# A change to a kernel

A Trainium2 kernel in raw Bass. Each change is traced through the code before it is run; then its result is given, and at the end why.

## The inputs

From the reference program:

~~~python
D_MODEL = 1024
BATCH = 1
SEQ = 1024
DEPTH = 1
DEC_BATCH = 8
DEC_SEQ = 4
PAST_LEN = 4096
PAGE_SIZE = 128
MLA_HEADS = 16
QK_NOPE = 64
QK_ROPE = 32
V_HEAD = 64
Q_LORA = 384
KV_LORA = 256
ROPE_THETA = 10000.0
Q_BLOCK = 128
ATTN_SCALE = (QK_NOPE + QK_ROPE) ** -0.5
SSM_EXPAND = 2
D_INNER = SSM_EXPAND * D_MODEL
SSM_HEADDIM = 64
SSM_HEADS = D_INNER // SSM_HEADDIM
SSM_GROUPS = 4
SSM_STATE = 128
CONV_WIDTH = 4
CONV_DIM = D_INNER + 2 * SSM_GROUPS * SSM_STATE
SSD_CHUNK = 256
D_FF = ((8 * D_MODEL // 3 + 255) // 256) * 256
ALPHA = (2.0 * DEPTH) ** 0.25
BETA = (8.0 * DEPTH) ** -0.25
IN_SPLITS = (Q_LORA, KV_LORA, QK_ROPE, D_INNER, CONV_DIM, SSM_HEADS, 2 * D_MODEL)
IN_OFFSETS = tuple(sum(IN_SPLITS[:i + 1]) for i in range(len(IN_SPLITS) - 1))
D_IN_PROJ = sum(IN_SPLITS)
kernel_name = "hybrid_mla_ssd_gated_deepnorm_step"
~~~

The reference program's inputs, by name, type and shape:

~~~text
x_prompt: float32 [1, 1024, 1024]
x_sample: float32 [8, 4, 1024]
cache_ckv: float32 [1, 320, 128, 256]
cache_kpe: float32 [1, 320, 128, 32]
state_ssm: float32 [1, 8, 32, 64, 128]
state_conv: float32 [1, 8, 3, 3072]
page_table: int32 [8, 32]
w_in: float32 [1, 1024, 7872]
b_gate: float32 [1, 2048]
q_norm_g: float32 [1, 384]
kv_norm_g: float32 [1, 256]
w_uq: float32 [1, 384, 1536]
w_ukv: float32 [1, 256, 2048]
conv_w: float32 [1, 4, 3072]
conv_b: float32 [1, 3072]
dt_bias: float32 [1, 32]
a_log: float32 [1, 32]
d_skip: float32 [1, 32]
ssm_norm_g: float32 [1, 2048]
w_branch_a: float32 [1, 1024, 1024]
w_branch_b: float32 [1, 2048, 1024]
w_out: float32 [1, 1024, 1024]
ln1_g: float32 [1, 1024]
ln1_b: float32 [1, 1024]
w_ffn_gate: float32 [1, 1024, 2816]
w_ffn_up: float32 [1, 1024, 2816]
w_ffn_down: float32 [1, 2816, 1024]
ln2_g: float32 [1, 1024]
ln2_b: float32 [1, 1024]
~~~

## The kernel

This version passes the check below. Parts that the changes do not touch are left out, as marked.

~~~python
from contextlib import ExitStack, contextmanager
import math
import numpy as np
import concourse.bass as bass
from concourse import mybir
F32 = mybir.dt.float32
F32R = mybir.dt.float32r
BF16 = mybir.dt.bfloat16
I32 = mybir.dt.int32
ALU = mybir.AluOpType
ACT = mybir.ActivationFunctionType
AX = mybir.AxisListType.X
P = 128
# ... lines 14 to 22 left out
DI, SH, SP_, SG, SN = 2048, 32, 64, 4, 128
CONV, CW = DI + 2 * SG * SN, 4
# ... lines 25 to 37 left out
        self.sem, self.n, self.loops = sem, 0, []
# ... lines 39 to 43 left out
    def adds(self, by):
        self.n += by
        return by
    def next(self, by=1):
        self.n += by
        return self.value()
# ... lines 50 to 72 left out
LEAD = 6
UNITS = {1: 6, 2: 18, 3: 74, 4: 74, 5: 74, 6: 74}
TOTAL_UNITS = 74 + 6 * 4 + 8 + 6 * (FF // 256)
def constants():
# ... lines 77 to 82 left out
    c = {"ident": np.eye(P), "ones": np.ones((P, P))}
# ... lines 84 to 91 left out
    c["after"] = np.where(at[None, :] <= at[:, None], 0.0, -1e30)
# ... lines 93 to 103 left out
    names = ["ident", "ones", "causal", "causal_s", "same_s", "after", "spread", "eighth", "batch", "newkeys", "fold"]
# ... lines 105 to 114 left out
def build(nc, a, o, stop=99, debug=None):
    sems = {}
    taken = {"yt_full0": ("x_full0", 48), "yt_full1": ("x_full1", 32), "gt_full0": ("st_full", 48),
# ... lines 118 to 133 left out
             "qk_hi": ("qn_hi", 3), "qk_lo": ("relu_ready", 36), "inv_done": ("cb_read", 36), "squares_added": ("bf_ready", 2), "tile_read": ("bt_read", 36), "uk_turned": ("norm_rooted", 2), "uk_ready": ("norm_inverted", 2), "lat_ready": ("norm_row", 6),
             "qlat_ready": ("norm_read", 6), "tok_ready": ("prod_ready", 32)}
    def sem(name):
        if name in taken:
            return sem(taken[name][0])
        if name not in sems:
            sems[name] = nc.alloc_semaphore(name)
        return sems[name]
# ... lines 142 to 153 left out
        if debug is not None and name in debug:
# ... lines 155 to 180 left out
    def const(name):
        at, n = where[name]
        return cst[:, at:at + n]
    ident, ones = const("ident"), const("ones")
    V_GATE, V_QN, V_KVN, V_SSM, V_L1G, V_L1B, V_L2G, V_L2B, V_END = 0, 16, 19, 21, 37, 45, 53, 61, 69
    ps = nc.alloc_psum_tensor("ps", [P, 8, 512], F32)
# ... lines 187 to 199 left out
    d_v = scratch("d_v", [HEADS, P, SEQ // P * VH])
    d_kr = scratch("d_kr", [ROPE, TOK])
    d_kvs = scratch("d_kvs", [KL, NS])
    d_small = scratch("d_small", [SH, TOK])
    d_y = scratch("d_y", [DI, TOK])
    d_att = scratch("d_att", [HEADS * VH, TOK])
    d_acum = scratch("d_acum", [SH, TOK])
    d_x = scratch("d_x", [D_MODEL, TOK])
    w_in = a["w_in"][0]
    w_uq, w_ukv = a["w_uq"][0], a["w_ukv"][0]
    w_a, w_b, w_o = a["w_branch_a"][0], a["w_branch_b"][0], a["w_out"][0]
    w_g, w_u, w_d = a["w_ffn_gate"][0], a["w_ffn_up"][0], a["w_ffn_down"][0]
    ar = Arena(floor)
    xst = [ar(f"xst{b}", [P, D_MODEL]) for b in range(4)]
    rows = ar("rows", [V_END, P])
    drow = ar("drow", [DI // P, 2])
    drow2 = ar("drow2", [DI // P, P])
    ar = Arena(floor)
    small = ar("small", [P, TOK])
    cq = ar("cq", [P, 3, TOK])
    ckv = ar("ckv", [P, 2, TOK])
    qn_hi, qn_lo = ar("qn_hi", [P, 3, TOK], F32R), ar("qn_lo", [P, 3, TOK], F32R)
    kn_hi, kn_lo = ar("kn_hi", [P, 2, TOK], F32R), ar("kn_lo", [P, 2, TOK], F32R)
    rope_t = ar("rope_t", [P, 2, TOK])
    sq = ar("sq", [P, 2, TOK])
    rs = ar("rs", [P, 2, TOK])
    tokst = [sq[:, b, 0:KL + ROPE] for b in range(2)]
    qh = [cq[:, 0], cq[:, 1]]
    kvh = [ckv[:, b, 0:SEQ] for b in range(2)]
    rot, qr = rs[:, 1], [rs[:, 0], ar("qr1", [P, TOK])]
    nstat, ninv = ar("nstat", [P, TOK // TS]), ar("ninv", [P, TOK // TS])
    vst = [t.rearrange("p a n -> p (a n)")[:, 0:4 * 512].rearrange("p (h a n) -> p h a n", h=4, n=VH) for t in (cq[:, 0:2], sq[:, :])]
    R2 = P
    SET_USES = 15
    VBANK = (2, 6, 5, 7)
    R0, R1 = NOPE, QH
    low = floor - 2 * 64 * (-(-KT * TOK * 4 // 64))
    HG = SH // SG
    at_conv = floor + 6 * 64 * (-(-TOK * 4 // 64))
    NCONV = CONV // P
    ar = Arena(floor)
    dt_, acs, dte, cdb = (ar(n, [P, 9, SH]) for n in ("dt_", "acs", "dte", "cdb"))
    cdp = ar("cdp", [P, DI // P, NB])
    at_z = ar.at
    dtr = ar("dtr", [SH, TOK])
    act_ = ar("act_", [SH, TOK])
    hb = ar("hb", [P, 2, SH])
    da, sp_u, sp_z, sp_w, sp_p = (ar(n, [P, 9, SH]) for n in ("da", "sp_u", "sp_z", "sp_w", "sp_p"))
    assert ar.at <= at_conv
    ar = Arena(at_conv)
    at_st = ar.at
    st = ar("st", [CW + 1 + NB * (CW - 1), CONV])
    at_cw = ar.at
    cw = ar("cw", [P, NCONV, CW + 1 + NB * (CW - 1)])
    xraw = [ar(f"xraw{b}", [P, CW - 1 + TOK]) for b in range(2)]
    xs7 = [ar(f"xs7{b}", [P, NB, CW - 1 + NT]) for b in range(2)]
    at_cv = ar.at
    cv = [ar(f"cv{b}", [P, TOK]) for b in range(2)]
    at_so = ar.at
    so = [ar(f"so{b}", [P, TOK]) for b in range(2)]
    at_ccol = ar.at
    ccol = ar("ccol", [P, NCONV, (NB + 1) * (CW - 1)])
    at_crow = ar.at
    crow = ar("crow", [(NB + 1) * (CW - 1), CONV])
    at_xo = ar.at
    xo = ar("xo", [P, 4, TOK])
    SETS, NEWS = 3, 4
    s_x, s_b, s_c, s_a = {}, {}, {}, {}
    def load_set(l, n):
        s_x[l], s_b[l], s_c[l] = ar(f"s_x{l}", [P, 4, n]), ar(f"s_b{l}", [P, n]), ar(f"s_c{l}", [P, n])
        s_a[l] = ar(f"s_a{l}", [P, HG, n])
    ar = Arena(at_z)
    zo = [ar(f"zo{b}", [P, TOK]) for b in range(2)]
    load_set(0, P)
# ... lines 274 to 279 stand in the diff
    s_e[0], s_g[0] = ar("s_e0", [P, HG, P]), ar("s_g0", [P, HG, P])
    s_xd[0], s_xe[0] = ar("s_xd0", [P, HG, SP_]), ar("s_xe0", [P, HG, SP_])
    assert ar.at <= at_cw
    ar = Arena(at_cw)
    s_g[1], s_xd[1] = ar("s_g1", [P, HG, P]), ar("s_xd1", [P, HG, SP_])
    s_y[0], s_y[1] = ar("s_y0", [P, 4, P]), ar("s_y1", [P, 4, P])
    assert ar.at <= at_cv
    ar = Arena(at_cv)
    s_e[1] = ar("s_e1", [P, HG, P])
    s_u = [ar(f"s_u{b}", [2 * NS, 2 * P]) for b in range(2)]
    UPD = ((0, 2, 0), (NS, 6, 0), (0, 2, P), (NS, 6, P))
    assert ar.at <= at_so
    ar = Arena(at_so)
    s_new = [ar(f"s_new{b}", [P, 4, P]) for b in range(NEWS)]
    assert ar.at <= at_ccol
    ar = Arena(at_ccol)
    s_xe[1] = ar("s_xe1", [P, HG, SP_])
    assert ar.at <= at_crow
    ar = Arena(at_crow)
    s_in = [ar(f"s_in{b}", [P, 4, P]) for b in range(NEWS)]
    s_it = ar("s_it", [P, 4, P])
    stout = ar("stout", [P, 4, P])
    assert ar.at <= at_xo
    ar = Arena(at_xo)
    load_set(1, P)
    load_set(2, P)
    state = ar("state", [P, HG, SP_])
    ar = Arena(low)
    QG = NB * HEADS
    HT = HEADS * NT
    kvb = [ar("kvb0", [P, NPG, KL]), None]
    kpb = [ar("kpb0", [P, NPG, ROPE]), None]
    at_wkv = ar.at
    wkv = ar("wkv", [P, 2, HEADS * P])
    at_kvt = ar.at
    kvt = ar("kvt", [P, 2, NPG, P])
    kpt = ar("kpt", [P, NPG // 4, P])
    qall = ar("qall", [P, NB, 3, HT])
    kns = ar("kns", [P, 2, NS])
    krs = ar("krs", [P, NS])
    kts = ar("kts", [P, KL])
    pgi, pgf = ar("pgi", [P, NB], I32), ar("pgf", [P, 2, NB])
    pgx = ar("pgx", [P, 2, NB], mybir.dt.uint32)
    qcur = [ar(f"qcur{b}", [P, 6, HT]) for b in range(2)]
    mx5, rowsum5 = ar("mx5", [P, 5]), ar("rowsum5", [P, 5])
    mrow, nrow, nshift, nmax, total, ri_ = (ar(n, [P, 1]) for n in ("mrow", "nrow", "nshift", "nmax", "total", "ri_"))
    snew = ar("snew", [HT, NS])
    at_g = ar.at
    kvb[1], kpb[1] = ar("kvb1", [P, NPG, KL]), ar("kpb1", [P, NPG, ROPE])
    NBK = NPG // 2
    prb = ar("prb", [P, NBK + 1, P])
    at_prt = ar.at + 704
    ar = Arena(at_prt)
    prt = ar("prt", [P, NBK + 1, P])
    oseq = ar("oseq", [P, NB, KL])
    ar = Arena(at_kvt)
    olat = ar("olat", [P, 2, HEADS, NS])
    oats = ar("oats", [P, HEADS // 2, NS])
    qb, kb, vb = [], [], []
    ar = Arena(low)
    for pp in range(2):
        qk = ar if pp else Arena(base)
        qb.append([qk(f"qb{pp}{h}", [QH, SEQ]) for h in range(2)])
        kb.append([qk(f"kb{pp}{h}", [QH, SEQ]) for h in range(2)])
        if pp == 1:
            at_split = ar.at
# ... lines 346 to 352 stand in the diff
    qs = ar("qs", [NOPE, HEADS, NS])
    qps = ar("qps", [ROPE, HEADS, NS])
    assert ar.at <= at_kvt + 2 * NPG * P * 4
    ar = Arena(at_g)
    pr = [[ar(f"pr{G}{i}", [P, (4 * G + 4 - i // 2) * P]) for i in range(8)] for G in range(2)]
    ptb = [[ar(f"ptb{slot}{h}", [P, 512]) for h in range(2)] for slot in range(2)]
    att = ar("att", [P, SEQ])
    rowmax, negmax, rowsum, rowinv = (ar(n, [P, 16]) for n in ("rowmax", "negmax", "rowsum", "rowinv"))
    NQ = SEQ // P
    qkh, qkl = [], []
    for pp, homes in enumerate(((at_whi, at_ukt), (at_split, ar.at))):
        ars = [Arena(at) for at in homes]
        qkh.append([[ars[h](f"{t}h{pp}{h}", [QH, SEQ], F32R) for t in "qk"] for h in range(2)])
        qkl.append([[ars[h](f"{t}l{pp}{h}", [QH, SEQ], F32R) for t in "qk"] for h in range(2)])
    ar = Arena(low)
    yt = [ar(f"yt{b}", [P, TOK]) for b in range(2)]
    gt = [ar(f"gt{b}", [P, TOK]) for b in range(2)]
    yz = ar("yz", [P, 4, TOK])
    assert ar.at <= at_wkv
    ahi, alo = ar("ahi", [P, KT, TOK], F32R), ar("alo", [P, KT, TOK], F32R)
    mm = ar("mm", [P, KT, TOK])
    assert ar.at >= at_g
    assert ar.at + 3 * TOK * 4 <= at_prt
    srow, sq2, murow, rsrow = ar("srow", [P, TOK]), ar("sq2", [P, 2, TOK]), ar("murow", [P, TOK]), ar("rsrow", [P, TOK])
    stat, inv = ar("stat", [P, TOK // TS]), ar("inv", [P, TOK // TS])
    at_part = ar.at
    part, gnorm = ar("part", [P, TOK]), [rsrow, ar("gnorm1", [P, TOK])]
    ar = Arena(low)
    fhi, flo = ar("fhi", [P, 4, TOK], F32R), ar("flo", [P, 4, TOK], F32R)
    ar = Arena(at_part)
    gain, offset = ar("gain", [P, D_MODEL]), ar("offset", [P, D_MODEL])
    moments, halves = ar("moments", [P, 9, 2]), ar("halves", [P, 9, 2, 6])
    deviation, factor = ar("deviation", [P, 9]), ar("factor", [P, 9])
    sq4 = [sq2[:, 0], sq2[:, 1], srow[:, :], murow[:, :]]
    fg = [sq2[:, 0], sq2[:, 1]]
    ff = [srow, rsrow]
    ytok = [Arena(low + 34048 + b * 4096)(f"ytok{b}", [P, D_MODEL]) for b in range(9)]
# ... lines 390 to 396 stand in the diff
        return bank, f"third_free{min(bank, 2)}"
    def step_of(g, c):
        return 9 * g + c, (9 * g + c) % 2, (8 * g + c) % SETS if c < 8 else SETS, P if c < 8 else NS
    block = nc.Block()
    o_ckv = [o["ckv_prompt"][0, 0], o["ckv_sample"][0].rearrange("b t c -> (b t) c")]
    o_kpe = [o["kpe_prompt"][0, 0], o["kpe_sample"][0].rearrange("b t c -> (b t) c")]
    ctx = ExitStack()
    ctx.enter_context(block)
    @block.sync
    def _(sp):
        k = Counts()
        for name, by in credit.items():
            sp.sem_inc(sem(name), by)
        first = where["ones"][0] + where["ones"][1]
        sp.dma_start(cst[:, 0:first], a["table"][:, 0:first]).then_inc(sem("ident_full"), 16)
        unit = [0]
        def weights(pieces):
            s = unit[0] % RAW
            if unit[0] >= RAW:
                sp.wait_ge(sem("unit_split"), k["unit_split"].next())
            for view, src in pieces:
                sp.dma_start(view(raw[:, s]), src).then_inc(sem(f"raw_full{s}"), k[f"raw_full{s}"].adds(16))
            unit[0] += 1
        def columns(n):
            return lambda r: r.rearrange("p (k n) -> p k n", n=n)
        def tile_of(w, col, n=P):
            return w[:, bass.ds(col, n)].rearrange("(k p) n -> p k n", p=P)
        def x_tile(t):
            src = a["x_prompt"][0, t * P:(t + 1) * P, :] if t < 8 else a["x_sample"].rearrange("b t d -> (b t) d")
            sp.dma_start(xst[t % 4][0:src.shape[0], :], src).then_inc(sem(f"x_full{t % 4}"), k[f"x_full{t % 4}"].adds(16))
        weights([(columns(P), tile_of(w_in, C_KV))])
        for t in range(3):
            x_tile(t)
        weights([(columns(P), tile_of(w_in, C_KV + P))])
        x_tile(3)
        for name, at, n in (("b_gate", V_GATE, 16), ("q_norm_g", V_QN, 3), ("kv_norm_g", V_KVN, 2),
                            ("ssm_norm_g", V_SSM, 16), ("ln1_g", V_L1G, 8), ("ln1_b", V_L1B, 8),
                            ("ln2_g", V_L2G, 8), ("ln2_b", V_L2B, 8)):
            sp.dma_start(rows[at:at + n, :], a[name][0].rearrange("(n p) -> n p", p=P)).then_inc(sem("rows_full"), 16)
        sp.dma_start(drow[:, :], a["d_skip"][0].rearrange("(n p) -> n p", p=2)).then_inc(sem("rows_full"), 16)
        for t in range(4, 9):
            sp.wait_ge(sem("x_turned"), k["x_turned"].next())
            x_tile(t)
        def small_unit():
            def part(j):
                return lambda r: r.rearrange("p (k n) -> p k n", n=P)[:, :, 32 * j:32 * j + 32]
            weights([(part(0), tile_of(w_in, C_DT, 32)), (part(1), tile_of(w_in, C_DT, 32)),
                     (part(2), tile_of(w_in, C_PE, 32))] +
                    [(lambda r, h=h: part(3)(r)[:, :, 16 * h:16 * h + 16], tile_of(w_in, C_PE + 16 * (1 - h), 16)) for h in range(2)])
        for j in range(3):
            weights([(columns(P), tile_of(w_in, C_Q + j * P))])
        small_unit()
        sp.dma_start(cst[:, first:], a["table"][:, first:]).then_inc(sem("cst_full"), 16)
        for j, (r0, r1) in enumerate(((0, R1), (R0, R2))):
            sp.dma_start(rope_t[r0:r1, j, :], a["rope"][j, r0:r1, :]).then_inc(sem("rope_full"), k["rope_full"].adds(16))
        with looped(sp, 2, {k["unit_split"]: 4} | {k[f"raw_full{s}"]: 16 for s in range(RAW)}) as i:
            for j in range(4):
                weights([(lambda r: r[:, 0:3 * 2 * QH].rearrange("p (k n) -> p k n", k=3),
                          tile_of(w_uq, (i * 4 + j) * 2 * QH, 2 * QH))])
        unit[0] += 4
        for j in range(4):
            weights([(columns(512), tile_of(w_ukv, j * 512, 512))])
        if stop < 3:
            return
        sp.wait_ge(sem("unit_done"), 14)
        sp.dma_start(st[0:CW, :], a["conv_w"][0]).then_inc(sem("st_full"), 16)
        sp.dma_start(st[CW:CW + 1, :], a["conv_b"]).then_inc(sem("st_full"), 16)
        sp.dma_start(st[CW + 1:, :], a["state_conv"][0].rearrange("b t c -> (b t) c")).then_inc(sem("st_full"), 16)
        def unit_of(n):
            if n < NCONV:
                weights([(columns(P), tile_of(w_in, C_XBC + (n + DI // P) % NCONV * P))])
            else:
                weights([(columns(P), tile_of(w_in, (C_Z if n < NCONV + 16 else C_G - DI) + (n - NCONV) * P))])
        for n in range(6):
# ... lines 471 to 480 left out
        def step(g, c):
# ... lines 482 to 488 left out
            for dst, src in ((s_x[l][:, :, 0:n], d_xbc[bass.ds(g * 512, 512), at].rearrange("(j p) n -> p j n", p=P)),
                             (s_b[l][:, 0:n], d_xbc[bass.ds(g * P + DI, P), at]),
                             (s_c[l][:, 0:n], d_xbc[bass.ds(g * P + DI + SG * SN, P), at]),
                             (s_a[l][:, :, 0:n], d_acum[bass.ds(g * HG, HG), at].partition_broadcast(P))):
                sp.dma_start(dst, src).then_inc(sem(f"step_full{l}"), k[f"step_full{l}"].adds(16))
        def old_state(g, q):
            if 8 * g + q >= NEWS:
                sp.wait_ge(sem("new_out"), 8 * g + q - NEWS + 1)
# ... lines 497 to 515 left out
        for i in range(LEAD):
# ... lines 517 to 519 left out
        for g in range(SG):
            for c in range(8):
# ... lines 522 to 527 left out
                elif g < SG - 1:
# ... lines 529 to 576 left out
                sp.wait_ge(sem("s_ready"), k["s_ready"].next(16))
# ... lines 578 to 596 left out
        sp.wait_ge(sem("s_ready"), k["s_ready"].next(16))
# ... lines 598 to 645 left out
    def _(pool):
# ... lines 647 to 718 left out
        for i in range(LEAD):
# ... lines 720 to 722 left out
        for g in range(SG):
# ... lines 724 to 727 left out
            for q in range(8):
                if third_with(g, q):
                    third()
                if q == 5 and g < SG - 1:
# ... lines 732 to 764 left out
        pool.wait_ge(sem("s_ready"), HEADS * NQ)
# ... lines 766 to 777 left out
    def _(pe):
# ... lines 779 to 785 left out
        def turn_x(t):
# ... lines 787 to 789 left out
            for j in range(KT):
                last = pe.transpose(x_banks(t)[:, j], xst[t % 4][0:n, j * P:(j + 1) * P], ident[0:n, 0:n])
# ... lines 792 to 816 left out
        pe.transpose(ps[:, 6, 0:V_END], rows[:, :], ident[0:V_END, 0:V_END])
        pe.wait_ge(sem("drow_wide"), 1)
        pe.transpose(ps[:, 6, 128:144], drow2[:, :], ident[0:16, 0:16]).then_inc(sem("vecs_turned"), 1)
# ... lines 820 to 856 left out
        def norm_rows(c):
# ... lines 858 to 861 left out
            for t in range(CH // TS):
                at = c * (CH // TS) + t
                last = pe.matmul(ps[:, 7 - c % 2, t * TS:(t + 1) * TS], ninv[0:TS, at:at + 1].broadcast_to([TS, P]), ident[0:TS, 0:TS],
# ... lines 865 to 881 left out
        def key_tile(i):
# ... lines 883 to 889 left out
            for j in range(2):
                pe.transpose(ps[0:n, 6 + i % 2, j * P:(j + 1) * P], ckv[:, j, i * P:i * P + n], ident[:, :])
            last = pe.transpose(ps[0:n, 6 + i % 2, KL:KL + ROPE], small[R0:R1, i * P:i * P + n], ident[R0:R1, R0:R1])
# ... lines 893 to 926 left out
        for v in range(2):
            for j in range(NCONV // 2):
                n = CW + 1 + NB * (CW - 1)
                last = pe.transpose(ps[:, 6 + v, j * n:(j + 1) * n], st[:, (v * 12 + j) * P:(v * 12 + j + 1) * P],
                                    ident[0:n, 0:n])
# ... lines 932 to 938 left out
        for i in range(9):
            n = P if i < 8 else NS
            last = pe.transpose(ps[0:n, 6, i * SH:(i + 1) * SH], dtr[:, i * P:i * P + n], ident[0:SH, 0:SH])
# ... lines 942 to 945 left out
        pe.matmul(ps[:, 7, 0:256], const("causal"), flat(da), start=True, stop=True)
        pe.matmul(ps[0:NS, 7, 256:288], const("causal_s")[0:NS], da[0:NS, 8], start=True, stop=True)
        pe.matmul(ps[:, 6, 0:256], ones, flat(da), start=True, stop=True)
        last = pe.matmul(ps[0:NS, 6, 256:288], const("same_s")[0:NS], da[0:NS, 8], start=True, stop=True)
# ... lines 950 to 952 left out
        for i in range(8):
            last = pe.matmul(ps[0:SH, 7 - i // 4, i % 4 * P:(i % 4 + 1) * P], da[:, i, :], const("causal"), start=True, stop=True)
# ... lines 955 to 957 left out
        last = pe.matmul(ps[0:SH, 7, 0:NS], da[0:NS, 8, :], const("causal_s")[0:NS], start=True, stop=True)
# ... lines 959 to 961 left out
        spread = const("spread")
# ... lines 963 to 971 left out
        def third():
# ... lines 973 to 978 left out
            if t >= LEAD - 1:
# ... lines 980 to 989 left out
        def ssm_pre(g, c):
# ... lines 991 to 998 left out
            for j in range(4):
                pe.transpose(ps[0:n, XT, j * P:(j + 1) * P], s_x[l][:, j, 0:n], ident)
            pe.transpose(ps[0:n, BC, 0:P], s_b[l][:, 0:n], ident)
            pe.matmul(ps[0:n, BC, P:P + n], s_b[l][:, 0:n], s_c[l][:, 0:n], start=True, stop=True).then_inc(sem("pre_ready"), k["pre_ready"].adds(1))
        def ssm_main(g, c):
# ... lines 1004 to 1007 left out
            elif g:
                pe.wait_ge(sem("new_out"), k["new_out"].next())
# ... lines 1010 to 1022 left out
        def old_state(q):
            pe.wait_ge(sem(f"si_full{q % NEWS}"), k[f"si_full{q % NEWS}"].next(16))
            for j in range(4):
                last = pe.transpose(ps[:, IT, j * P:(j + 1) * P], s_in[q % NEWS][:, j], ident)
            last.then_inc(sem("it_turned"), k["it_turned"].adds(1))
        def ssm_samples(g):
            _, b, _, _ = step_of(g, 8)
            pe.wait_ge(sem("state_ready"), k["state_ready"].next())
            for j in range(4):
                last = pe.transpose(ps[:, PR, j * P:(j + 1) * P], state[:, 2 * j:2 * j + 2].rearrange("p h q -> p (h q)"), ident)
# ... lines 1033 to 1042 left out
            for q in range(NB):
# ... lines 1044 to 1055 left out
                if q:
                    pe.wait_ge(sem("new_out"), k["new_out"].next())
# ... lines 1058 to 1063 left out
                if q == 5 and g < SG - 1:
                    ssm_pre(g + 1, 0)
        def turn_conv_rows(i):
# ... lines 1067 to 1071 left out
            for j in range(4):
                last = pe.transpose(ps[0:(NB + 1) * (CW - 1), 6 + i % 2, j * P:(j + 1) * P], ccol[:, i * 4 + j, :], ident)
            last.then_inc(sem("crow_turned"), k["crow_turned"].adds(1))
        for i in range(LEAD):
            if i == 3:
                ssm_pre(0, 0)
            elif i == LEAD - 1:
# ... lines 1079 to 1084 left out
        for g in range(SG):
# ... lines 1086 to 1095 left out
        pe.wait_ge(sem("xd_ready"), k["xd_ready"].next())
        pe.wait_ge(sem("kr_full"), k["kr_full"].next(96))
        pe.wait_ge(sem("bf_ready"), k["bf_ready"].next(2))
        def scores(pp, G, i, whole=False):
            q, h, b = 4 * G + 3 - i // 2, i % 2, i % 2
            if G == 0 and i == 0 and not whole:
                pe.wait_ge(sem(f"head_full{pp}"), k[f"head_full{pp}"].next(32))
                pe.wait_ge(sem("qk_lo"), k["qk_lo"].next(4))
            first_bank = 2 * b + (i // 2 % 2 if G == 0 else 0)
            pe.wait_ge(sem(f"s_read{b}"), k[f"s_read{b}"].held() - (1 if G == 0 and i >= 2 else 0))
            length = (q + 1) * P
            for c in range(0, length, 512):
                w = min(512, length - c)
                bank = ps[:, first_bank + c // 512, 0:w]
                if whole:
                    pe.matmul(bank, qb[pp][h][:, q * P:(q + 1) * P], kb[pp][h][:, c:c + w], start=True, stop=True)
                else:
                    (qh_, kh), (ql, kl) = qkh[pp][h], qkl[pp][h]
                    for part, (x, y) in enumerate(((qh_, kh), (qh_, kl), (ql, kh))):
                        pe.matmul(bank, x[:, q * P:(q + 1) * P], y[:, c:c + w], start=part == 0, stop=part == 2)
            at = q * P
            last = pe.matmul(ps[:, first_bank + at // 512, at % 512:at % 512 + P], ident_b[:, :], after_b[:, :], start=False, stop=True,
                             skip_group_check=True)
            last.then_inc(sem("s_ready"), k["s_ready"].adds(1))
        def turn_probs(G, kb_):
            c0 = max(kb_ - 4 * G, 0)
            if kb_ >= 4 * G:
                pe.wait_ge(sem("n_ready"), k["n_ready"].next(2))
            for h in range(2):
                pe.wait_ge(sem(f"pt_read{h}"), k[f"pt_read{h}"].held())
                for c in range(c0, 4):
                    last = pe.transpose(ps[:, 4 + h, c * P:(c + 1) * P], pr[G][2 * (3 - c) + h][:, kb_ * P:(kb_ + 1) * P], ident)
                last.then_inc(sem(f"t_ready{h}"), k[f"t_ready{h}"].adds(1))
        def weigh(pp, G, kb_):
            c0 = max(kb_ - 4 * G, 0)
            first = kb_ == 4 * G + 3
            if first:
                pe.wait_ge(sem(f"o_read{G}"), k[f"o_read{G}"].held())
            for h in range(2):
                last = pe.matmul(ps[64 * h:64 * h + 64, 6 + G, c0 * P:512], vb[pp][h][:, kb_, :], ptb[kb_ % 2][h][:, c0 * P:512],
                                 start=first, stop=kb_ == 0, skip_group_check=True)
            if kb_ == 0:
                last.then_inc(sem("o_ready"), k["o_ready"].adds(1))
        def later_rows(pp, final=False):
            for i in range(8):
                scores(pp, 1, i, final)
                if i % 2 == 0:
                    turn_probs(0, 3 - i // 2)
                    if i:
                        weigh(pp, 0, 4 - i // 2)
                    elif not final:
                        weigh(1 - pp, 1, 0)
        def earlier_rows(pp, more=True):
            for i in range(8):
                if more:
                    scores(1 - pp, 0, i)
                turn_probs(1, 7 - i)
                if not more and stop >= 6:
                    turn_key_weights(i)
                if i:
                    weigh(pp, 1, 8 - i)
                else:
                    weigh(pp, 0, 0)
        def turn_key_weights(i):
            if i == 0:
                pe.wait_ge(sem("late_full"), k["late_full"].next(96))
                for b in range(2):
                    pe.wait_ge(sem(f"s_read{b}"), k[f"s_read{b}"].same())
            if i >= 4:
                pe.wait_ge(sem("uk_ready"), k["uk_ready"].next())
            for h in range(2 * i, 2 * i + 2):
                for j in range(2):
                    last = pe.transpose(ps[0:NOPE, i % 4, (h % 2 * 2 + j) * P:(h % 2 * 2 + j + 1) * P], wkv[:, j, h * P:h * P + NOPE], ident)
            last.then_inc(sem("uk_turned"), k["uk_turned"].adds(1))
# ... lines 1170 to 1181 stand in the diff
            later_rows(1)
            earlier_rows(1)
            later_rows(0)
        earlier_rows(0)
        later_rows(1)
        earlier_rows(1, False)
        for h in range(2):
            pe.wait_ge(sem(f"pt_read{h}"), k[f"pt_read{h}"].same())
        weigh(1, 1, 0)
        if stop < 6:
            return
        pe.wait_ge(sem("uk_ready"), k["uk_ready"].next(4))
        for j in range(2):
            for h in range(HEADS):
                last = pe.matmul(ps[:, j, h * NS:(h + 1) * NS], ukt[:, h, j * P:(j + 1) * P], qs[:, h, :], start=True, stop=True)
        last.then_inc(sem("lat_ready"), k["lat_ready"].adds(1))
        for b in range(2):
            pe.wait_ge(sem(f"pt_read{b}"), k[f"pt_read{b}"].same())
            pe.wait_ge(sem(f"o_read{b}"), k[f"o_read{b}"].same())
        def turn_keys(b, i, first=False):
            if i < 2 or i == 2 + NBK // 2 * 2:
                h = 0 if i == 0 else 1
                if i < 2:
                    pe.wait_ge(sem(f"kv_full{b}{h}"), k[f"kv_full{b}{h}"].next(32))
            if not first or i >= 3:
                pe.wait_ge(sem(f"keys_read{(i + 1) % 2}"), k[f"keys_read{(i + 1) % 2}"].next())
            for r in range(4):
                if i < 2:
                    src = kpb[b][:, 16 * i + 4 * r:16 * i + 4 * r + 4, :].rearrange("p r c -> p (r c)")
                else:
                    g, j = divmod(i - 2, 2)
                    src = kvb[b][:, 8 * r + 4 * (g % 2) + g // 2, j * P:(j + 1) * P]
                last = pe.transpose(ps[:, 4 + i % 3, r * P:(r + 1) * P], src, ident)
            last.then_inc(sem("keys_turned4"), k["keys_turned4"].adds(1))
        def key_scores(b):
            half = lambda c, s: ps[64 * s:64 * s + 64, c, :]
            pe.wait_ge(sem("cur_ready"), k["cur_ready"].next(5))
            for c in range(4):
                pe.wait_ge(sem("keys_read0"), k["keys_read0"].value(5 - 2 * c))
                pe.wait_ge(sem("keys_read1"), k["keys_read1"].value(4 - 2 * c))
                for r in range(4 if c == 0 else 0):
                    for s in range(2):
                        for bank in range(4):
                            rows_ = slice(32 * bank, 32 * bank + 32)
                            pe.matmul(half(bank, s)[:, r * P:(r + 1) * P], qcur[b][rows_, 2 + bank, :], kpt[rows_, 2 * r + s, :],
                                      start=r == 0, stop=False, skip_group_check=True)
                for j in range(2):
                    for s in range(2):
                        g = 2 * c + s
                        last = pe.matmul(half(c, s), qcur[b][:, j, :], kvt[:, j, 4 * g:4 * g + 4, :].rearrange("p r n -> p (r n)"),
                                         start=False, stop=j == 1, skip_group_check=True)
                last.then_inc(sem("scores_ready"), k["scores_ready"].adds(1))
                if c == 0:
                    pe.wait_ge(sem("olat_read"), k["olat_read"].held())
                    for j in range(2):
                        pe.matmul(ps[0:HT, 7, KL:KL + NS], qcur[b][:, j, :], kns[:, j, :], start=j == 0, stop=False)
                    pe.matmul(ps[0:HT, 7, KL:KL + NS], qcur[b][:, 2, :], krs[:, :], start=False, stop=True).then_inc(sem("new_ready"), k["new_ready"].adds(1))
        def turn_weights(c):
            pe.wait_ge(sem("probs_ready"), k["probs_ready"].next())
            blocks = range(4 * c, 4 * c + 4) if c < 4 else (NBK,)
            for i in blocks:
                at = ps[:, c, (i % 4) * P:(i % 4 + 1) * P] if c < 4 else ps[:, 7, 384:512]
                last = pe.transpose(at, prb[:, i, :], ident)
            last.then_inc(sem("weights_turned"), k["weights_turned"].adds(1))
        def values(b, r):
            if r == 0:
                pe.wait_ge(sem("weights_read1"), k["weights_read1"].next(3))
                pe.wait_ge(sem("weights_read0"), k["weights_read0"].next(2))
            for c in range(4):
                for s in range(2):
                    last = pe.matmul(ps[64 * s:64 * s + 64, 7, 0:KL], prt[:, 4 * c + r, 64 * s:64 * s + 64], kvb[b][:, 8 * r + 4 * s + c, :],
                                     start=r == c == 0, stop=r == c == 3 and s == 1)
            if r % 2:
                last.then_inc(sem("kv_used"), k["kv_used"].adds(1))
            if r == 3:
                pe.matmul(ps[0:64, 7, 0:KL], prt[:, NBK, 0:64], kts[:, :], start=False, stop=True)
                pe.matmul(ps[:, 7, KL:KL + 5], const("fold"), rowsum5[:, :], start=True, stop=True,
# ... lines 1259 to 1282 left out
        for q in range(NB):
            for j in range(2):
                last = pe.matmul(ps[:, 2 + j, q * HT:(q + 1) * HT], oseq[:, q, j * P:(j + 1) * P], const("fold")[:, 0:HT], start=True, stop=True)
# ... lines 1286 to 1304 left out
        def group_rows(c0, c1):
            for c in range(c0, c1):
# ... lines 1307 to 1310 left out
                for t in range(CH // TS):
                    at = c * (CH // TS) + t
                    last = pe.matmul(ps[:, 7 - c % 2, t * TS:(t + 1) * TS], inv[0:TS, at:at + 1].broadcast_to([TS, P]), ident[0:TS, 0:TS],
# ... lines 1314 to 1370 left out
        def spread(c):
            pe.wait_ge(sem("inverted"), k["inverted"].next())
            for t in range(CH // TS):
                at = c * (CH // TS) + t
                last = pe.matmul(ps[:, 7, t * TS:(t + 1) * TS], inv[0:TS, at:at + 1].broadcast_to([TS, P]), ident[0:TS, 0:TS], start=True, stop=True)
# ... lines 1376 to 1424 left out
        def sum_onto(i):
            n = P if i < 8 else NS
            at, bank = slice(i * P, i * P + n), (6, 0, 2, 4)[i % 4]
            for e in range(KT):
                last = pe.matmul(ps[0:n, bank + e // 4, e % 4 * P:(e % 4 + 1) * P], mm[:, e, at], ident, start=False, stop=e % 4 == 3)
# ... lines 1430 to 1445 left out
    def _(act):
# ... lines 1447 to 1602 left out
        def ssm_samples(g):
# ... lines 1604 to 1607 left out
            for q in range(NB):
# ... lines 1609 to 1612 left out
                act.wait_ge(sem("new_out"), k["new_out"].next())
                act.dma_start(rows_(o["ssm_sample"][0, q]), s_new[q % NEWS][:, :, :]).then_inc(sem(f"new_stored{q % NEWS}"), k[f"new_stored{q % NEWS}"].adds(16))
                if q == 5 and g < SG - 1:
                    ssm_exps(g + 1, 0)
            y_store(g, 8)
        for i in range(LEAD):
# ... lines 1619 to 1621 left out
        for g in range(SG):
# ... lines 1623 to 1750 left out
        for g in range(4):
# ... lines 1752 to 1761 left out
            act.activation(stat[0:TS, :], ps[0:TS, 6, CH:CH + TOK // TS], ACT.Sqrt, bias=epsc[0:TS, 1:2],
                           scale=1.0 / (DI // SG)).then_inc(sem("rooted"), k["rooted"].adds(1))
# ... lines 1764 to 1842 left out
    def _(dve):
# ... lines 1844 to 2036 left out
        if stop < 4:
            return
        def ssm_prep(g, c):
            _, b, l, n = step_of(g, c)
            wide = lambda t, m: t[0:n, c, g * HG:(g + 1) * HG].unsqueeze(2).broadcast_to([n, HG, m])
            dve.wait_ge(sem(f"step_full{l}"), k[f"step_full{l}"].next(64))
            dve.tensor_tensor(s_g[b][0:n, :, 0:n], s_a[l][0:n, :, 0:n], wide(acs, n), ALU.subtract).then_inc(sem("dm_ready"), k["dm_ready"].adds(1))
            dve.wait_ge(sem("pre_ready"), k["pre_ready"].next())
            xt = ps[0:n, 3, :].rearrange("p (h q) -> p h q", q=SP_)
            dve.tensor_tensor(s_xd[b][0:n], xt, wide(dt_, SP_), ALU.mult).then_inc(sem("xd_ready"), k["xd_ready"].adds(1))
            dve.wait_ge(sem("bt_read"), k["bt_read"].next())
            dve.tensor_tensor(s_cb[b][0:n, 0:n], ps[0:n, 4, P:P + n],
                              (const("causal") if n == P else const("causal_s"))[0:n, :], ALU.mult).then_inc(sem("cb_read"), k["cb_read"].adds(1))
        def ssm_decays(g, c):
            _, b, l, n = step_of(g, c)
            if c:
                dve.wait_ge(sem("e_ready"), k["e_ready"].next())
                dve.tensor_tensor(s_e[b][:, :, 0:n], s_e[b][:, :, 0:n], s_c[l][:, 0:n].unsqueeze(1).broadcast_to([P, HG, n]),
                                  ALU.mult).then_inc(sem("ec_ready"), k["ec_ready"].adds(1))
            dve.wait_ge(sem("cb_read"), k["cb_read"].same())
            dve.wait_ge(sem("exp_ready"), k["exp_ready"].next())
            dve.tensor_tensor(s_g[b][0:n, :, 0:n], s_g[b][0:n, :, 0:n],
                              s_cb[b][0:n, 0:n].unsqueeze(1).broadcast_to([n, HG, n]), ALU.mult).then_inc(sem("g_ready"), k["g_ready"].adds(1))
        def ssm_y(g, c):
            _, b, l, n = step_of(g, c)
            dve.wait_ge(sem(f"y_stored{b}"), k[f"y_stored{b}"].held(16))
            for j in range(4):
                last = dve.scalar_tensor_tensor(out=s_y[b][:, j, 0:n], in0=s_x[l][:, j, 0:n], scalar=dskip[:, g * 4 + j:g * 4 + j + 1],
                                                in1=ps[:, 5, j * n:(j + 1) * n], op0=ALU.mult, op1=ALU.add)
            last.then_inc(sem("y_out"), k["y_out"].adds(1))
        def ssm_state(g, c):
            if c:
                dve.wait_ge(sem("state_read"), k["state_read"].next())
                dve.tensor_tensor(state[:, :, :], state[:, :, :], cdb[:, c, g * HG:(g + 1) * HG].unsqueeze(2).broadcast_to([P, HG, SP_]), ALU.mult).then_inc(step.sem, step.adds(1))
                dve.wait_ge(step.sem, step.same())
            dve.wait_ge(sem("prod_ready"), k["prod_ready"].next())
            prod = ps[:, 6, :].rearrange("p (h q) -> p h q", q=SP_)
            if c:
                dve.tensor_tensor(state[:, :, :], state[:, :, :], prod, ALU.add).then_inc(sem("state_ready"), k["state_ready"].adds(1))
            else:
                dve.tensor_copy(state[:, :, :], prod).then_inc(sem("state_ready"), k["state_ready"].adds(1))
        def sample_rows(g, q):
            _, b, _, _ = step_of(g, 8)
            for r in range(2):
                last = dve.tensor_scalar(s_u[q % 2][NS * r:NS * r + NS, :].rearrange("p (a n) -> p a n", a=2),
                                         s_xe[b][0:NS].rearrange("p (a r h) q -> p r a (h q)", a=2, r=2)[:, r],
                                         const("batch")[0:NS, q:q + 1], None, ALU.mult)
            last.then_inc(sem("u_ready"), k["u_ready"].adds(1))
        def ssm_samples(g):
            dve.wait_ge(sem("end_turned"), k["end_turned"].next())
            if g == 0:
                dve.wait_ge(sem("stored"), 80)
            dve.wait_ge(sem("st_stored"), k["st_stored"].held(16))
            dve.tensor_copy(stout[:, :, :], ps[:, 6, :].rearrange("p (j n) -> p j n", n=P)).then_inc(sem("end_read"), k["end_read"].adds(1))
            dve.wait_ge(sem("xe_ready"), k["xe_ready"].next(9))
            for q in range(2):
                sample_rows(g, q)
            for q in range(NB):
                l = q % NEWS
                dve.wait_ge(sem("upd_ready"), k["upd_ready"].next())
                dve.wait_ge(sem(f"new_stored{l}"), k[f"new_stored{l}"].held(16))
                for j in range(4):
                    last = dve.scalar_tensor_tensor(
                        out=s_new[l][:, j], in0=s_in[l][:, j], in1=ps[:, UPD[j][1], UPD[j][2]:UPD[j][2] + P], op0=ALU.mult, op1=ALU.add,
                        scalar=cdp[:, g * 4 + j, q:q + 1])
                last.then_inc(sem("new_out"), k["new_out"].adds(1))
                if q < NB - 2:
                    sample_rows(g, q + 2)
                if q == 5 and g < SG - 1:
                    ssm_prep(g + 1, 0)
                    ssm_decays(g + 1, 0)
            dve.wait_ge(sem("off_done"), k["off_done"].next(8))
            ssm_y(g, 8)
# ... lines 2110 to 2115 stand in the diff
            conv_rows(i)
        ssm_decays(0, 0)
        for i in range(2, 6):
            conv_rows(i)
        for g in range(SG):
            for c in range(8):
                ssm_prep(g, c + 1)
                ssm_decays(g, c + 1)
                dve.wait_ge(sem("y_ready"), k["y_ready"].next())
                ssm_y(g, c)
                ssm_state(g, c)
            ssm_samples(g)
# ... lines 2128 to 2135 stand in the diff
            dve.wait_ge(sem("pages_full"), k["pages_full"].next(16 * NB))
            dve.tensor_copy(pgf[:, 0], pgi[:, :]).then_inc(step.sem, step.adds(1))
            dve.wait_ge(step.sem, step.same())
            dve.tensor_scalar(pgf[:, 0], pgf[:, 0], 8.0, const("eighth"), ALU.mult, ALU.add).then_inc(step.sem, step.adds(1))
            dve.wait_ge(step.sem, step.same())
            dve.tensor_scalar(pgf[:, 1], pgf[:, 0], 1.0, None, ALU.add).then_inc(step.sem, step.adds(1))
            dve.wait_ge(step.sem, step.same())
            dve.tensor_copy(pgx[:, :, :], pgf[:, :, :]).then_inc(sem("index_ready"), k["index_ready"].adds(1))
        def row_max(G, i):
            n = G * 8 + i
            length = (4 * G + 4 - i // 2) * P
            first_bank = 2 * (i % 2) + (i // 2 % 2 if G == 0 else 0)
            src = ps[:, first_bank:first_bank + 2, :].rearrange("p a n -> p (a n)")[:, 0:length] if G else ps[:, first_bank, 0:length]
            dve.wait_ge(sem("s_ready"), k["s_ready"].next())
            dve.tensor_reduce(negmax[:, n:n + 1], src, AX, ALU.max, negate=True).then_inc(sem("m_ready"), k["m_ready"].adds(1))
        def row_inverse(G, i):
            n = G * 8 + i
            dve.wait_ge(sem(f"s_read{i % 2}"), k[f"s_read{i % 2}"].next())
            dve.reciprocal(rowinv[:, n:n + 1], rowsum[:, n:n + 1]).then_inc(sem("inv_ready"), k["inv_ready"].adds(1))
        def turned(G, kb_):
            c0 = max(kb_ - 4 * G, 0)
            dve.wait_ge(sem("t_ready0"), k["t_ready0"].next())
            dve.tensor_copy(ptb[kb_ % 2][0][:, c0 * P:512], ps[:, 4, c0 * P:512]).then_inc(sem("pt_read0"), k["pt_read0"].adds(1))
        def first_lower_parts(i):
            h, t = divmod(i, 2)
            dve.wait_ge(sem("qk_hi"), k["qk_hi"].next())
            dve.tensor_tensor(qkl[1][h][t][:, :], (qb, kb)[t][1][h][:, :], qkh[1][h][t][:, :].bitcast(F32), ALU.subtract).then_inc(sem("qk_lo"), k["qk_lo"].adds(1))
        def later_rows(first=False):
            for i in range(8):
                row_max(1, i)
                row_inverse(*((1, i - 1) if i else (0, 7)))
                if i % 2 == 0:
                    turned(0, 3 - i // 2)
                if first and i - 1 in FIRST_SPLITS:
                    first_lower_parts(FIRST_SPLITS.index(i - 1))
        def earlier_rows(more=True):
            for i in range(8):
                if more:
                    row_max(0, i)
                if more or i == 0:
                    row_inverse(*((0, i - 1) if i else (1, 7)))
                turned(1, 7 - i)
        for i in range(8):
            row_max(0, i)
            if i:
                row_inverse(0, i - 1)
        later_rows(True)
        page_rows()
        with looped(dve, HEADS // 4 - 1, {k["s_ready"]: 32, k["m_ready"]: 32, k["inv_ready"]: 32, k["t_ready0"]: 24,
                                          k["pt_read0"]: 24} | pairs(k, {"s_read": 16})):
            earlier_rows()
            later_rows()
            earlier_rows()
            later_rows()
        earlier_rows()
        later_rows()
        earlier_rows(False)
        if stop < 6:
            return
        dve.wait_ge(sem("late_full"), k["late_full"].next(96))
        for b in range(2):
            dve.memset(qcur[b][:, 2:6, :], 0.0).then_inc(step.sem, step.adds(1))
        dve.memset(mx5[:, :], -1e30).then_inc(step.sem, step.adds(1))
        dve.memset(rowsum5[:, :], 0.0).then_inc(step.sem, step.adds(1))
        dve.wait_ge(sem("prompt_over"), 1)
        dve.memset(prb[:, NBK, :], 0.0).then_inc(step.sem, step.adds(1))
        dve.wait_ge(step.sem, step.same())
        for r in range(4):
            dve.tensor_copy(qall[32 * r:32 * r + 32, :, 2, :].rearrange("p b (h t) -> p b h t", t=NT),
                            qps[:, :, :].rearrange("p h (b t) -> p b h t", t=NT)).then_inc(step.sem, step.adds(1))
        dve.wait_ge(step.sem, step.same())
        dve.wait_ge(sem("qlat_ready"), k["qlat_ready"].next(2))
        def queries(b, q):
# ... lines 2209 to 2222 left out
        def sequence(b, q, more):
# ... lines 2224 to 2226 left out
            dve.tensor_tensor(snew[:, :], ps[0:HT, 7, KL:KL + NS], const("newkeys")[0:HT, bass.ds(q * NS, NS)], ALU.add).then_inc(step.sem, step.adds(1))
# ... lines 2228 to 2521 left out
~~~

## The check

Each version is built for the chip and then run in the instruction-level simulator with its race detector on. The run must end, and the outputs must be finite and agree with the reference within bounds. A version can fail by a data race, a semaphore race, a deadlock, NaN or inf, wrong values, a read of memory that it has not written, or a refusal by the build. The simulator fills memory that was never written with NaN and refuses most reads of bytes that still belong to an earlier tile. The race detector takes semaphore waits and drains, with what follows from them, as order. Queue order serves between TensorE's matmuls and transposes, except in the row-tile case below; on another engine it does not order a compute instruction's write after an earlier compute instruction's read, whatever the distance. It also counts as data races, when nothing orders them, two engines on one PSUM bank and 32-partition quadrant, reads included; two matmuls from different row tiles of one tiling mode into one bank and quadrant; and two Pool instructions in which different Q7 cores both read or both write the same 16 partitions, the cores being counted from each operand's start partition. A wait on an engine's compute instruction covers its earlier compute instructions. Most reads of SBUF or PSUM bytes last written under another tensor's name are refused, padding included.

## Change 1, to the kernel above

~~~diff
--- before.py
+++ after.py
@@ -274,6 +274,7 @@
     load_set(SETS, NS)
     s_bt = [ar(f"s_bt{b}", [P, P]) for b in range(2)]
     s_cb = [ar(f"s_cb{b}", [P, P]) for b in range(2)]
+    ident_b, after_b = ar("ident_b", [P, P], BF16), ar("after_b", [P, P], BF16)
     assert ar.at <= at_conv
     s_e, s_g, s_xd, s_xe, s_y = {}, {}, {}, {}, {}
     ar = Arena(at_st)
@@ -346,7 +347,6 @@
             assert ar.at + 4 * SEQ * 4 <= at_wkv
             ar = Arena(at_kvt)
         vb.append([ar(f"vb{pp}{h}", [P, SEQ // P, VH]) for h in range(2)])
-    ident_b, after_b = ar("ident_b", [P, P], BF16), ar("after_b", [P, P], BF16)
     assert ar.at <= floor
     at_ukt = ar.at
     ukt = ar("ukt", [NOPE, HEADS, KL])
@@ -390,7 +390,7 @@
     sqb = yz[:, :, :].rearrange("p a n -> p (a n)")[:, 0:KT * CH].rearrange("p (e n) -> p e n", n=CH)
     NF = FF // 256
     def third_with(g, q):
-        return g < SG - 1 or q < 8 - LEAD
+        return g < SG - 1 or q in (4, 7)
     SPLITS, FIRST_SPLITS = (3, 4, 5, 6), (1, 2, 3, 5)
     def bank_of(t):
         bank = (0, 1, 2, 5, 7, 1)[t] if t < LEAD else t % 2
@@ -1170,12 +1170,13 @@
         per_two = {k["s_ready"]: 32, k["n_ready"]: 32, k["o_ready"]: 4} | {k["qk_lo"]: 8} | pairs(k, {"head_full": 32, "s_read": 16, "pt_read": 24,
                    "t_ready": 24, "o_read": 2})
         for i in range(8):
+            if i == 1:
+                pe.wait_ge(sem("new_out"), k["new_out"].next())
             scores(0, 0, i, True)
         pe.wait_ge(sem("head_full0"), k["head_full0"].next(32))
         pe.wait_ge(sem("bt_read"), k["bt_read"].next())
         pe.wait_ge(sem("cb_read"), k["cb_read"].next())
         pe.wait_ge(sem("y_out"), k["y_out"].next())
-        pe.wait_ge(sem("new_out"), k["new_out"].next())
         later_rows(0, True)
         with looped(pe, HEADS // 4 - 1, per_two):
             earlier_rows(0)
@@ -2110,6 +2111,8 @@
         def conv_rows(i):
             dve.wait_ge(sem("crow_turned"), k["crow_turned"].next())
             dve.tensor_copy(crow[:, i * 512:(i + 1) * 512], ps[0:27, 6 + i % 2, :]).then_inc(sem("crow_ready"), k["crow_ready"].adds(1))
+        dve.tensor_copy(ident_b[:, :], ident).then_inc(sem("bf_ready"), k["bf_ready"].adds(1))
+        dve.tensor_copy(after_b[:, :], const("after")).then_inc(sem("bf_ready"), k["bf_ready"].adds(1))
         dve.wait_ge(sem("prep_read"), k["prep_read"].next(3))
         ssm_prep(0, 0)
         for i in range(2):
@@ -2128,8 +2131,6 @@
         if stop < 5:
             return
         dve.wait_ge(sem("unit_done"), 74)
-        dve.tensor_copy(ident_b[:, :], ident).then_inc(sem("bf_ready"), k["bf_ready"].adds(1))
-        dve.tensor_copy(after_b[:, :], const("after")).then_inc(sem("bf_ready"), k["bf_ready"].adds(1))
         def page_rows():
             dve.memset(krs[:, :], 0.0).then_inc(sem("pads_ready"), k["pads_ready"].adds(1))
             dve.memset(kts[:, :], 0.0).then_inc(sem("pads_ready"), k["pads_ready"].adds(1))
~~~

### Trace

1. Hunks in order.
 - `ident_b, after_b` move to the arena begun at `at_z`, after `s_cb`.
 - They leave the low arena, so `at_ukt`, `ukt`, `qs`, `qps` and one home of `qkh`/`qkl` shift down.
 - `third_with(3, q)` becomes q in (4, 7) in place of q in (0, 1).
 - PE's last `new_out` wait moves from after eight `scores` to before i = 1.
 - The two bf16 copies with their `bf_ready` increments move on DVE to before `prep_read`, and disappear after `unit_done` 74.

2. Space. `at_z` is floor + 4·1152 + 512 = floor + 5120. Then `zo` takes 8448, set 0 takes 2048 + 512 + 512 + 4096 = 7168, set 3 takes 512 + 128 + 128 + 1024 = 1792, and `s_bt`/`s_cb` take 2048. That reaches floor + 24576. Two bf16 rows of 256 bytes end at floor + 25088. `at_conv` is floor + 6·4224 = floor + 25344, so the assert holds with 256 bytes left.

3. Who else lives in floor + 24576..25088? The prep arena ends at `at_z` + 4224·2 + 256 + 5·1152 = floor + 19584, which is below. `ckv[:, 1]` spans floor + 21120..25344, so the new bytes lie under `ckv`/`kvh[1]`, whose last readers are earlier transposes and head stores. The DVE lines that order those stores are left out. DVE already writes prep buffers over `ckv[:, 0]` before this point, and the new copies follow the convolution stage; this stays a residual risk.

4. Does anything overwrite them before the last `scores`? From low = floor − 67584: `kvt` starts at floor − 14336 and ends at floor + 18432, `kpt` ends at floor + 22528, and `qall` covers floor + 22528..28672, an overlap. DVE writes `qall` after its last `row_max`, which waited for the final `s_ready`, and after `prompt_over`. PE's reads are therefore complete. Latent queries depend on `lat_ready`, later still on PE. `krs`, zeroed by `page_rows`, lies above 28672. Closed.

5. The shifted homes. If both `vb` pairs are placed as the printed end suggests, `at_ukt` drops by 512 bytes. The vacated bytes belonged to the same region below floor, protected by unit 74, and `qps` stays under its assert. The ends move away from the SSM buffers, so no new tenant is met.

6. `bf_ready`. It counts 2 on DVE; PE waits `.next(2)`, and `squares_added` begins at offset 2. The number of increments is unchanged, so values agree. The copies are fp32 SBUF to bf16 SBUF on DVE, which is legal. `const("after")` is in the second table load; the wait for `cst_full` on DVE's path is not printed.

7. What did the old `bf_ready` give PE besides data? It implied DVE's `ssm_samples(3)` and unit 74. Bank 2 is read by DVE for the update at q = 7, and `scores(0, 0, 1)` writes bank 2·1 + 0 = 2. The new wait `if i == 1: pe.wait_ge(sem("new_out"), ...)` stands in front, and new_out for q = 7 is the last read. Bank 0 at i = 0 is not in `UPD`. Bank 3 at i = 3 was read for `xd_ready`, which is waited. Bank 5 is read by `ssm_y(3, 8)`; PE waits `y_out` before `later_rows`, the first user of banks 4 and 5. Bank 6 is covered by `new_out`. Closed for DVE.

8. Can the low arena be loaded before unit 74 now? `kr_full` 96 still guards PE's operands, but its issuing lines are left out. DVE keeps its own `unit_done` wait before `page_rows` and `row_max`.

9. Thirds. The count in the last group remains two, so t = 94 and 95 take banks 0 and 1 as before. Pool uses the same `third_with`. Is bank 1 still being evacuated when i = 2 writes it? At i = 2 the `s_read0` threshold is 2 − 1 = 1, which the starting credit already meets, so that gives no order. DVE and Pool print no evacuation here, so it presumably falls to ACT. An ACT result that ACT makes after that evacuation, if PE waits for it, would order it; those lines are left out. No printed line shows the conflict.

10. Deadlock. DVE's early copies wait for nothing new. The `new_out` wait at i = 1 needs `upd_ready` for q = 7, already issued by PE. Weight prefetch runs several units ahead, so two later thirds need no data blocked behind them as far as printed.

11. Weighing. Space, later tenants and DVE bank order close on printed lines. The removed DVE order is deliberately replaced by the early `new_out` wait. The riskiest access is `scores(0, 0, 1)` on bank 2, closed by that wait; the remaining doubts are bank 1 after t = 95 and the `kvh[1]` stores. The forecast is a pass, with a data race as the alternative.

Verdict before the run: it passes the check (chance of passing: 69 in 100).

### Result

The version passed the check.

## Why change 1 passed

A near version failed with a data race:

~~~text
PsumBankConflict: PSUM bank conflict (core 0): DVE READ(ps) and the earlier PE WRITE(ps) both use PSUM bank 2, partitions 0-31, and nothing orders them: the earlier instruction is PE instruction #6711 and engine DVE is only synchronized with PE instructions through #6707.
Prior Instruction I-9498 :  PE Matmult out=[dt.float32@ps_set+1408:[[4096, 128], [1, 128]]] in=[dt.bfloat16@after_b_121_set:[[128, 128], [1, 128]], dt.bfloat16@ident_b_120_set:[[128, 128], [1, 128]]] start_tensor_calc=False stop_tensor_calc=True tile_size=(128, 128) tile_position=(0, 0)  update:S[s_ready]++1
[cut]
~~~

From that version to this one:

~~~diff
--- before.py
+++ after.py
@@ -1171,4 +1171,6 @@
                    "t_ready": 24, "o_read": 2})
         for i in range(8):
+            if i == 1:
+                pe.wait_ge(sem("new_out"), k["new_out"].next())
             scores(0, 0, i, True)
         pe.wait_ge(sem("head_full0"), k["head_full0"].next(32))
@@ -1176,5 +1178,4 @@
         pe.wait_ge(sem("cb_read"), k["cb_read"].next())
         pe.wait_ge(sem("y_out"), k["y_out"].next())
-        pe.wait_ge(sem("new_out"), k["new_out"].next())
         later_rows(0, True)
         with looped(pe, HEADS // 4 - 1, per_two):
~~~

The weak place is PE's first prompt scores. `scores(0, 0, 1)` writes bank 2 (`first_bank` = 2·1 + 0), while `UPD` has DVE's sample updates read banks 2 and 6. In the passing kernel the `bf_ready` copies stood after `ssm_samples(3)` on DVE, so PE's `k["bf_ready"].next(2)` covered those reads too. Change 1 moves the copies in front of `ssm_prep(0, 0)`, and that cover goes.

The line that keeps it right is `pe.wait_ge(sem("new_out"), k["new_out"].next())` under `if i == 1`. DVE adds `new_out` after each q's four reads, so the wait for the last q covers them; `scores(0, 0, 0)` uses bank 0, outside `UPD`.

The near version kept that wait below the eight `scores`, just before `later_rows`. Its message names a PE write at `ps_set+1408` = 2·512 + 384, bank 2, from `after_b` and `ident_b`: the mask matmul of `scores(0, 0, 1)`, where q = 3. The DVE instruction is cut off; it is likely the q = 7 update of group 3. The rule is that of the message and the PSUM skill page: two engines on one bank and quadrant need an order, reads included.

On a chip. No chip run of this version is shown, and a pass in the simulator leaves that open.

The trace in hindsight. Step 7 decided it: it saw that the old `bf_ready` wait also ordered DVE's sample reads, and that the `new_out` wait now does so before bank 2 is written. The sums of steps 2 to 4 recount: 25088 of 25344 bytes, and `qall` over the new tiles only later.

Steps 3, 8, 9 and 10 leaned on left-out lines; the `s_read0` threshold in step 9 depends on `held` and on `credit`, which are not printed. The pass settles, for the check, the doubts about bank 1 after t = 95, the `kvh[1]` stores, the table load behind `const("after")` and the low arena.

To carry over. When a producer is moved earlier on its engine, list what the wait on its semaphore covered by engine order besides the data, and find for each PSUM bank the wait that now stands before the first new write.
